# A change to a kernel

A Trainium2 kernel in raw Bass. Each change is traced through the code before it is run; then its result is given, and at the end why.

## The inputs

From the reference program:

~~~python
D_MODEL = 1024
BATCH = 1
SEQ = 128
DEPTH = 1
DEC_BATCH = 1
DEC_SEQ = 512
PAST_LEN = 256
GRID_W = 64
D_ATTN = D_MODEL // 2
HEAD_DIM = 64
N_HEADS_A = D_ATTN // HEAD_DIM
WIN_ROWS = 8
WIN_COLS = 16
D_POOL = D_MODEL // 4
POOL_WINDOWS = (2, 4, 8, 16)
POOL_GROUP_DIM = D_POOL // len(POOL_WINDOWS)
D_CONV = D_MODEL // 4
CONV_WIDTH = 31
D_MIX = D_ATTN + D_POOL + D_CONV
D_IN = 3 * D_ATTN + D_POOL + 2 * D_CONV
N_EXPERTS = 16
N_GROUPS = 4
EXPERTS_PER_GROUP = N_EXPERTS // N_GROUPS
TOP_K = 2
D_FF = 512
EPS = 1e-6
kernel_name = "hybrid_natten_pool_conformer_moe_diffusion_step"
_drawn_inputs = setup_inputs
def setup_inputs(seed: int = 0) -> dict:
    key = jax.random.key(seed)
    ks = jax.random.split(key, 32)
    def nrm(k, shape, s):
        return jax.random.normal(k, shape, jnp.float32) * s
    return {
        "x_prompt": nrm(ks[0], (BATCH, SEQ, D_MODEL), 1.0),
        "x_sample": nrm(ks[1], (DEC_BATCH, DEC_SEQ, D_MODEL), 1.0),
        "cache_k": nrm(ks[2], (DEC_BATCH, DEPTH, PAST_LEN, N_HEADS_A, HEAD_DIM), 1.0),
        "cache_v": nrm(ks[3], (DEC_BATCH, DEPTH, PAST_LEN, N_HEADS_A, HEAD_DIM), 1.0),
        "c": nrm(ks[4], (DEC_BATCH, D_MODEL), 1.0),
        "c_ctx": nrm(ks[5], (D_MODEL,), 1.0),
        "w_ada": nrm(ks[6], (DEPTH, D_MODEL, 6 * D_MODEL), 0.5 * D_MODEL ** -0.5),
        "b_ada": nrm(ks[7], (DEPTH, 6 * D_MODEL), 0.02),
        "norm1_g": 1.0 + nrm(ks[8], (DEPTH, D_MODEL), 0.1),
        "norm2_g": 1.0 + nrm(ks[9], (DEPTH, D_MODEL), 0.1),
        "w_in": nrm(ks[10], (DEPTH, D_MODEL, D_IN), D_MODEL ** -0.5),
        "w_out": nrm(ks[11], (DEPTH, D_MIX, D_MODEL), D_MIX ** -0.5),
        "rpb": nrm(ks[12], (DEPTH, N_HEADS_A, 2 * WIN_ROWS - 1, 2 * WIN_COLS - 1), 0.1),
        "pool_w": nrm(ks[13], (DEPTH, len(POOL_WINDOWS), POOL_GROUP_DIM, POOL_GROUP_DIM), POOL_GROUP_DIM ** -0.5),
        "pool_scale": 1.0 + nrm(ks[14], (DEPTH, D_POOL), 0.1),
        "conv_w": nrm(ks[15], (DEPTH, CONV_WIDTH, D_CONV), CONV_WIDTH ** -0.5),
        "conv_b": nrm(ks[16], (DEPTH, D_CONV), 0.02),
        "conv_ln_g": 1.0 + nrm(ks[17], (DEPTH, D_CONV), 0.1),
        "conv_ln_b": nrm(ks[18], (DEPTH, D_CONV), 0.02),
        "conv_pw_w": nrm(ks[19], (DEPTH, D_CONV, D_CONV), D_CONV ** -0.5),
        "conv_pw_b": nrm(ks[20], (DEPTH, D_CONV), 0.02),
        "w_router": nrm(ks[21], (D_MODEL, N_EXPERTS), D_MODEL ** -0.5),
        "b_router": nrm(ks[22], (N_EXPERTS,), 0.01),
        "moe_w_gate": nrm(ks[23], (DEPTH, N_EXPERTS, D_MODEL, D_FF), D_MODEL ** -0.5),
        "moe_w_up": nrm(ks[24], (DEPTH, N_EXPERTS, D_MODEL, D_FF), D_MODEL ** -0.5),
        "moe_w_down": nrm(ks[25], (DEPTH, N_EXPERTS, D_FF, D_MODEL), D_FF ** -0.5),
        "final_g": 1.0 + nrm(ks[26], (D_MODEL,), 0.1),
    }
def setup_inputs(seed=0):
    import zlib
    import numpy as np
    out = dict(_drawn_inputs(seed))
    spreads = {}
    factors = {'cache_k': 3.01,
     'rpb': 8.0,
     'pool_scale': 2.688,
     'conv_b': 6.061,
     'conv_ln_g': 2.879,
     'conv_ln_b': 6.258,
     'conv_pw_b': 8.0}
    for name, (base, spread) in spreads.items():
        noise = np.random.default_rng([zlib.crc32(name.encode()), seed]).standard_normal(out[name].shape)
        drawn = base * np.exp(spread * noise) if base else spread * noise
        out[name] = __import__('jax').numpy.asarray(drawn.astype(out[name].dtype))
    for name, factor in factors.items():
        out[name] = (out[name] * factor).astype(out[name].dtype)
    return out
~~~

## The kernel

This version passes the check below. Parts that the changes do not touch are left out, as marked.

~~~python
from contextlib import ExitStack
import numpy as np
import concourse.bass as bass
from concourse import mybir
from concourse.alu_op_type import AluOpType as ALU
ACT = mybir.ActivationFunctionType
F32 = mybir.dt.float32
U32 = mybir.dt.uint32
I32 = mybir.dt.int32
AX = mybir.AxisListType
P = 128
D = 1024
KD = D // P
NCTX = 128
NLAT = 512
NTOK = NLAT + NCTX
TT = NTOK // P
# ... lines 18 to 23 left out
NE, NG, EPG = 16, 4, 4
# ... lines 25 to 37 left out
EXTRA = 32
WIDE = 2
VISIT = [0, 1, 12, 2, 6, 7, 13, 3, 8, 9, 14, 4, 10, 11, 15, 5]
def held(c):
    return P if c > 96 else 96 if c > 64 else 64
def most_overflow():
    left, n = 2 * NTOK, 0
    for least in sorted(c + 1 + EXTRA * (p == WIDE) for p, c in enumerate(CAP)) + [P] * (2 * NTOK // P):
        if left < least:
            return n
        left, n = left - least, n + 1
MAXOV = most_overflow()
MAXOV += MAXOV % 2
NT = NE + MAXOV + 2
# ... lines 52 to 58 stand in the diff
CO, _o = {}, 0
for _n, _w in CW:
    CO[_n] = (_o, _o + _w)
    _o += _w
# ... lines 63 to 111 left out
def fill_plan(evacuation):
    plan = [(("vec",), "D")]
# ... lines 114 to 135 left out
    for i in range(1, TT + LAG):
        if 1 < i < TT:
            plan.append((("wo", i, 0), "D"))
        if i >= LAG:
            plan += [(("hT", i - LAG, 0), "A"), (("hT", i - LAG, 1), "A")]
        if i < TT:
            plan.append((("wo", i, 1), "D"))
        if i >= TT:
# ... lines 144 to 150 stand in the diff
STEPS = PAIRS + 3
BESIDE = {0: [("pw", 0)], 1: [("pw", 1)], 2: [("pwc",)], 3: [("ada", 9)], 4: [("adT", 9)], 15: [("modT",)],
          PAIRS + 1: [("Sc", 0), ("Sc", 1)], PAIRS + 2: [("wo", 0, 0)]}
PLAN = fill_plan(False)
TAKEN = fill_plan(True)
NTH = {key: n for n, (key, _) in enumerate(PLAN)}
# ... lines 157 to 176 left out
def build(nc, t):
    ctx = ExitStack()
    def sb(name, shape, dt=F32):
# ... lines 180 to 182 left out
    bank = [ctx.enter_context(nc.psum_tensor(f"bank{i}", [P, 512], F32)) for i in range(8)]
# ... lines 184 to 186 left out
    rb = sb("rb", [P, 16952])
    rc = sb("rc", [P, KD * NTOK])
    re = sb("re", [P, 5440])
# ... lines 190 to 193 left out
    adr = sb("adr", [P, P])
    mod = sb("mod", [P, 6, 2, KD])
# ... lines 196 to 203 left out
    wts = sb("wts", [P, 2, TT])
# ... lines 205 to 207 left out
    def K(name):
        return cst[:, CO[name][0]:CO[name][1]]
    def V(name):
        return (vecT if name in dict(VR) else cwT)[:, VO[name][0]:VO[name][0] + VO[name][1]]
    ident = K("ident")
    hT = ra[:, :].rearrange("p (k n) -> p k n", k=KD)
    bc = ra[:, 0:4096].rearrange("p (b n) -> p b n", b=4)
# ... lines 215 to 227 left out
    pts = cuts[11].rearrange("p (b n) -> p b n", b=2)
    hT0 = cuts[9].rearrange("p (k n) -> p k n", k=KD)
    ckr = cuts[10][:, 0:1024].rearrange("p (j n) -> p j n", j=2)
    odd = rb[:, 0:12288].rearrange("p (q n) -> p q n", q=3)
# ... lines 232 to 240 stand in the diff
    junk = re[:, 2048:3072]
    junk2 = ra[:, 4096:5120]
    e0, e1, e2, e3 = 2 * LC, 2 * LC + 2 * NTOK, 2 * LC + 2 * NTOK + 2 * NACC, 2 * LC + 4 * NTOK + 2 * NACC
    yc = re[:, 0:e0].rearrange("p (m n) -> p m n", m=2)
    sg = re[:, e0:e1].rearrange("p (m n) -> p m n", m=2)
    acc = re[:, e1:e2].rearrange("p (m n) -> p m n", m=2)
# ... lines 247 to 254 left out
    yo = re[:, 0:2048].rearrange("p (b n) -> p b n", b=2)
    gs = re[:, 2048:3072].rearrange("p (b n) -> p b n", b=2)
    hidT = re[:, 3072:4096].rearrange("p (b f n) -> p b f n", b=2, f=FC)
    wset = [[slots[:, s, :] for s in EVEN], [odd[:, q, :] for q in range(3)]]
    fy = slots[:, :, :].rearrange("p a b -> p (a b)")[:, 0:2 * TT * D].rearrange("p (c k n) -> p c k n", c=TT, k=2)
# ... lines 260 to 267 stand in the diff
    S = {n: sem(n) for n in """cst_in rest_in w3_in vec_in cw_in small_in poolw_in cachek_in cachev_in rpb_in rpad_out rwin_out raw_in bc_in bc2_in
        psum_full evac_a evac_d cond_zero cond_ready ssq_ready ms_ready sqrt_ready xn_ready mod_ready h_ready h0_ready
# ... lines 270 to 277 stand in the diff
    w_odd = [sem(f"w_odd{i}") for i in range(3)]
    x_in = [sem(f"x_in{i}") for i in range(TT)]
    h2_out = [sem(f"h2_out{i}") for i in range(2)]
    xg_in = [sem(f"xg_in{i}") for i in range(2)]
    y_out = [sem(f"y_out{i}") for i in range(2)]
    fy_in = [sem(f"fy_in{i}") for i in range(TT)]
    def chained(eng, name):
        n = [0]
        def link(ins):
            n[0] += 1
            ins.then_inc(S[name], 1)
            eng.wait_ge(S[name], n[0])
        return link
    def filled(eng, *key):
        eng.wait_ge(S["psum_full"], NTH[key] + 1)
        return bank[BANK[key]]
    def emptied(eng, *key):
        eng.wait_ge(S["evac_a" if WHO[key] == "A" else "evac_d"], TURN[key])
# ... lines 296 to 303 left out
    def ge(eng, s, n):
        if not (isinstance(n, int) and n <= 0):
            eng.wait_ge(S[s] if isinstance(s, str) else s, n)
# ... lines 307 to 320 left out
    def turn(i, b):
        return 2 * i + b if isinstance(i, int) else NE
    def place(n):
        return VISIT[n] if n < NE else n
# ... lines 325 to 336 left out
    def y_stored(i, b):
        if isinstance(i, int):
            return stored(b, 2 * i + b) + 16 * max(0, i - NE // 2)
        return i * 16 + (stored(b, NE) - 16 * (NE // 2))
    block = ctx.enter_context(nc.Block())
    @block.sync
    def _(sp):
        sp.dma_start(cst[:, 0:P], t["consts"][:, 0:P]).then_inc(S["cst_in"], 16)
        for n, (key, _) in enumerate(LOADS):
# ... lines 346 to 363 left out
            if kind == "ada":
                src = t["w_ada"][0].rearrange("(k p) n -> p k n", p=P)[:, :, 512 * j:512 * j + 512]
            elif kind == "in":
                src = t["w_in"][0].rearrange("(k p) n -> p k n", p=P)[:, :, 512 * j:min(512 * j + 512, 2304)]
            else:
                src = t["w_out"][0].rearrange("(k p) n -> p k n", p=P)[:, 4 * j:4 * j + 4, :]
            if n == 13:
# ... lines 371 to 374 left out
                for c in (96, 64):
                    at_q = [q for q in range(NE) if held(CAP[q]) == c]
                    rest = t["yd"][at_q[0] * P:(at_q[-1] + 1) * P, :].rearrange("(q p) n -> p q n", p=P)[c:P]
                    sp.dma_start(rest, cuts[11][0:P - c, :].unsqueeze(1).to_broadcast([P - c, len(at_q), D])).then_inc(
                        S["zeros_out"], 16)
            k, w = src.shape[1], src.shape[2]
            if key == ("in", 3):
                dst = slots[:, SLOT[n], :].rearrange("p (k n) -> p k n", k=KD)
                sp.dma_start(dst[:, 0:2], src[:, 0:2]).then_inc(S["w3_in"], 16)
                sp.dma_start(dst[:, 2:KD], src[:, 2:KD]).then_inc(w_slot[SLOT[n]], 16)
                continue
            sp.dma_start(slots[:, SLOT[n], 0:k * w].rearrange("p (k n) -> p k n", k=k), src).then_inc(w_slot[SLOT[n]], 16)
# ... lines 387 to 394 left out
        for q in range(3):
            sp.wait_ge(S["psum_full"], NTH[LOADS[NLOAD - 3 + q][1]] + 1)
            load(0, q, 0)
            if q == 0:
                emptied(sp, "aT", 4)
                load(1, 0, 1)
                for r in (1, 2):
                    src = t["w_ada"][0].rearrange("(k p) n -> p k n", p=P)[:, :, 512 * (9 + r):512 * (10 + r)]
                    sp.dma_start(odd[:, r, :].rearrange("p (k n) -> p k n", k=KD), src).then_inc(w_odd[r], 16)
        for r in (1, 2):
            sp.wait_ge(S["psum_full"], NTH["ada", 9 + r] + 1)
            if r == 2:
                for b in range(2):
# ... lines 408 to 415 stand in the diff
                if isinstance(tile, int) and tile == WTILE:
                    sp.wait_ge(S["more_y_evac"], 1)
                    for q in range(4):
                        sp.dma_start(t["yd"][MORE * P:MORE * P + EXTRA, 256 * q:256 * q + 256],
                                     yo2[32 * q:32 * q + 32, :]).then_inc(S["more_out"], 16)
                return
            row = place(tile) * P
            for h in range(2):
                sp.dma_start(t["yd"][row:row + 64, 512 * h:512 * h + 512],
                             yo[64 * h:64 * h + 64, b, 0:512]).then_inc(y_out[b], 16)
            if held(cap(tile)) == 96:
                for q in range(4):
                    sp.dma_start(t["yd"][row + 64:row + 96, 256 * q:256 * q + 256],
                                 yo[32 * q:32 * q + 32, b, 512:768]).then_inc(y_out[b], 16)
        for tile in range(NE - 2):
# ... lines 431 to 433 left out
            at_n = 1 + MAXOV + place(tile + 2) - 2
            e = sp.value_load(oi[0:1, at_n:at_n + 1], min_val=0, max_val=NE - 1)
            sp.wait_ge(S["gu_full"], tile * 4 + 2)
            load(b, 0, e)
            sp.wait_ge(S["gu_full"], tile * 4 + 4)
            load(b, 1, e)
            sp.wait_ge(S["y_full"], tile * 2 + 2)
# ... lines 441 to 443 left out
        def load_more(b, tile, n):
            at_n = slice(n + 1, n + 2) if isinstance(n, int) else bass.ds(n + 1, 1)
            e = sp.value_load(oi[0:1, at_n], min_val=0, max_val=NE - 1)
            sp.wait_ge(S["gu_full"], tile * 4 + 2)
            load(b, 0, e)
            sp.wait_ge(S["gu_full"], tile * 4 + 4)
            load(b, 1, e)
            sp.wait_ge(S["y_full"], tile * 2 + 2)
# ... lines 452 to 482 left out
    def _(act):
        link = chained(act, "act_chain")
        sc = nc.scalar
        def evac(out, in_, func=ACT.Copy, last=True, **kw):
            ins = sc.activation(out, in_, func, **kw)
            if last:
                ins.then_inc(S["evac_a"], 1)
        o = 0
        for name, rows in VR:
            src = t[name]
            if len(src.shape) == 2:
                src = src[0]
# ... lines 495 to 607 left out
        for m in range(2):
            evac(mT[:, 4 + m, NLAT:NTOK], b[:, m * P:(m + 1) * P], ACT.Identity, last=m == 1,
                 scale=V("pool_scale")[:, m:m + 1])
# ... lines 611 to 680 left out
        def xt_out(i, b):
            c = cap(turn(i, b))
            act.wait_ge(S["xt_full"], i * 4 + (2 * b + 1))
            ge(act, "gu_full", i * 8 + (4 * b - 4))
            sc.activation(xt[:, b, 0:4, 0:c], bank[0][:, :].rearrange("p (k n) -> p k n", k=4)[:, :, 0:c],
                          ACT.Copy).then_inc(S["xt_evac_a"], 1)
        def tiles(i, b):
            c = cap(turn(i, b))
            wide = turn(i, b) == WTILE
            n = c + EXTRA * wide
            ge(act, "hid_done", i * 4 + (2 * b - 2))
            for h in range(2):
                act.wait_ge(S["gu_full"], i * 8 + (4 * b + (2 if small(turn(i, b)) else h + 1)))
                if small(turn(i, b)):
                    sc.activation(gs[:, b, P * h:P * h + P], bank[2][:, P * h:P * h + P], ACT.Silu).then_inc(S["silu_done"], 1)
                    continue
                if wide:
                    sc.activation(gs2[:, 2 * h:2 * h + 2], halves(bank[2 + h], n)[:, :, P:n], ACT.Silu)
                sc.activation(halves(gs[:, b, 2 * c * h:], c), halves(bank[2 + h], n)[:, :, 0:c],
                              ACT.Silu).then_inc(S["silu_done"], 1)
            xt_out(i + b, 1 - b)
            if turn(i, b) == WTILE - 1:
# ... lines 703 to 711 stand in the diff
            if small(turn(i, b)):
                act.wait_ge(S["hidT_full"], smalls(turn(i, b)))
# ... lines 714 to 738 stand in the diff
    @block.vector
    def _(dve):
        link = chained(dve, "dve_chain")
        v = nc.vector
        def evac(out, in_):
            v.tensor_copy(out, in_).then_inc(S["evac_d"], 1)
# ... lines 745 to 753 left out
        def mean_of(i):
# ... lines 755 to 760 left out
            v.tensor_scalar(ss[:, 0, i:i + 1], ss[:, 0, i:i + 1], 1.0 / D, EPS, ALU.mult, ALU.add).then_inc(S["ms_ready"], 1)
# ... lines 762 to 827 left out
            emptied(dve, "S", 8 * tile + 7)
# ... lines 829 to 852 left out
        def add_mixed(i, hf):
# ... lines 854 to 856 left out
            cols = slice(512 * hf, 512 * hf + 512)
# ... lines 858 to 911 left out
        def beats(values, groups, out):
            w = 16 * groups
            mine = values.rearrange("p (g e) -> p g e", g=groups).unsqueeze(3).to_broadcast([P, groups, 4, 4])
# ... lines 915 to 949 left out
        ex, rk, ofs, jt, row, til, ov, tt_, sl = (q10[:, q] for q in range(9))
# ... lines 951 to 956 left out
        rank, rows = ranks[:, 0:n], ranks[:, n:]
# ... lines 958 to 963 left out
        v.tensor_tensor(firsthot, three(sel2[:, 0:n])[:, :, 0:2], K("tok").unsqueeze(2).to_broadcast([P, TT, 2]),
                        ALU.mult).then_inc(S["tiles_hot"], 1)
# ... lines 966 to 971 left out
        tab = room[:, 0:48].rearrange("p (t e) -> p t e", t=3)
# ... lines 973 to 1015 left out
        link(v.scalar_tensor_tensor(tt_, tt_, float(NE), bs, ALU.add, ALU.subtract))
        link(v.tensor_tensor(tt_, tt_, ov, ALU.mult))
        link(v.tensor_tensor(til, bs, tt_, ALU.add))
        link(v.tensor_scalar(ov, ov, -1.0, 1.0, ALU.mult, ALU.add))
        link(v.scalar_tensor_tensor(ov, rk, float(P), ov, ALU.is_ge, ALU.mult))
        link(v.scalar_tensor_tensor(row, ov, -float(P), row, ALU.mult, ALU.add))
# ... lines 1022 to 1032 stand in the diff
        tv = pa_[:, 64:64 + MAXOV * NE].rearrange("p (j e) -> p j e", j=MAXOV)
        jj = K("iota")[:, 0:MAXOV].unsqueeze(2).to_broadcast([P, MAXOV, NE])
        def row16(ap):
            return ap.unsqueeze(1).to_broadcast([P, MAXOV, NE])
# ... lines 1037 to 1048 left out
        for k in range(2):
            link(v.tensor_tensor(tmp, aff, hot[:, k], ALU.mult))
            link(v.tensor_reduce(wts[:, k, :], three(tmp), AX.X, ALU.add))
        link(v.tensor_tensor(pf[:, 1, 0:TT], wts[:, 0, :], wts[:, 1, :], ALU.add))
# ... lines 1053 to 1064 stand in the diff
            ge(dve, "gu_full", i * 8 + (4 * b - 4))
            v.tensor_copy(xt[:, b, 4:8, 0:c],
                          bank[1][:, :].rearrange("p (k n) -> p k n", k=4)[:, :, 0:c]).then_inc(S["xt_evac_d"], 1)
# ... lines 1068 to 1074 stand in the diff
        def tiles(i, b):
            c = cap(turn(i, b))
            wide = turn(i, b) == WTILE
            n = c + EXTRA * wide
            ge(dve, "y_full", i * 4 + (2 * b - 2))
            for h in range(2):
                dve.wait_ge(S["silu_done"], i * 4 + (2 * b + h + 1))
                dve.wait_ge(S["gu_full"], i * 8 + (4 * b + (4 if small(turn(i, b)) else h + 3)))
                if small(turn(i, b)):
                    cols = slice(P * h, P * h + P)
                    v.tensor_tensor(hid[:, b, cols], gs[:, b, cols], bank[3][:, cols], ALU.mult).then_inc(S["hid_done"], 1)
# ... lines 1086 to 1088 left out
                v.tensor_tensor(hidT[:, b, 2 * h:2 * h + 2, 0:c], halves(gs[:, b, 2 * c * h:], c),
                                halves(bank[6 + h], n)[:, :, 0:c], ALU.mult).then_inc(S["hid_done"], 1)
            if small(turn(i, b)):
                dve.wait_ge(S["hidT_full"], smalls(turn(i, b)))
                v.tensor_copy(hidT[:, b, 1:FC:2, 0:64],
# ... lines 1094 to 1109 stand in the diff
            v.tensor_scalar(ss[:, 0, c:c + 1], ss[:, 0, c:c + 1], 1.0 / D, EPS, ALU.mult, ALU.add).then_inc(S["ms3_ready"], 1)
        def inverse(c):
            dve.wait_ge(S["sqrt3_ready"], c + 1)
            v.reciprocal(ss[:, 2, c:c + 1], ss[:, 1, c:c + 1]).then_inc(S["rms3_ready"], 1)
        def finished(c):
# ... lines 1115 to 1138 stand in the diff
        finished(TT - 1)
    @block.gpsimd
    def _(pool):
        link = chained(pool, "pool_chain")
# ... lines 1143 to 1147 left out
        for name, rows in VR2:
            src = t[name]
            if len(src.shape) == 2:
                src = src[0]
            o = VO[name][0]
            pool.dma_start(cwrow[o:o + rows, :], src.rearrange("(a p) -> a p", p=P)).then_inc(S["cw_in"], 16)
# ... lines 1154 to 1164 left out
        g.memset(re[:, 0:e0], 0.0).then_inc(S["pads_ready"], 1)
        def modulation(vec, a=0, n=KD):
            emptied(pool, "adT", 2 * vec + (a + n) // 4 - 1)
            m = mod[:, vec, :, a:a + n]
            def both(rows):
# ... lines 1170 to 1185 left out
        flat = t["rwin"].rearrange("q h a w -> (q h a w)")
# ... lines 1187 to 1225 left out
        def row(vec, who):
            r = (2 * vec + who) * KD
            return t["modr"][r:r + KD, :].rearrange("a b -> (a b)").unsqueeze(0).to_broadcast([P, D])
# ... lines 1229 to 1241 left out
        pool.dma_start(t["modr"][0:48, :], mrow).then_inc(S["mrow_out"], 16)
        pool.wait_ge(S["mrow_out"], 16)
        for q, (vec, who) in enumerate(((0, 1), (0, 0), (2, 1), (1, 1))):
            pool.dma_start(bc[:, q, :], row(vec, who)).then_inc(S["bc_in"], 16)
        emptied(pool, "aT", 4)
        for q, vec in enumerate((2, 1)):
            pool.dma_start(bc2[:, q, :], row(vec, 0)).then_inc(S["bc2_in"], 16)
        for i in range(TT):
            if i < TT - 1:
                pool.wait_ge(S["hn_ready"], i + 1)
                g.tensor_tensor(h2[:, i % 2, :], h2[:, i % 2, :], bc[:, 3, :], ALU.add).then_inc(S["h2_ready"], 1)
                pool.wait_ge(S["h2_ready"], i + 1)
            else:
                pool.wait_ge(S["h2_last"], 1)
            pool.dma_start(t["h2d"][i * P:(i + 1) * P, :], h2[:, i % 2, :]).then_inc(h2_out[i % 2], 16)
        def gate_rows():
# ... lines 1258 to 1265 stand in the diff
            c, at_n = P, bass.ds(tile, 1)
            if isinstance(tile, int):
                c, at_n = cap(tile), slice(place(tile), place(tile) + 1)
            g.tensor_copy(gi[:, b:b + 1], ridx[:, at_n]).then_inc(S["gi_ready"], 1)
            pool.wait_ge(S["gi_ready"], tile - 1)
            pool.sem_inc(S["gi_seen"], 1)
            g.indirect_dma_start(xg[0:c, b, :], None, t["h2d"],
                                 bass.IndirectOffsetOnAxis(ap=gi[0:c, b:b + 1], axis=0)).then_inc(xg_in[b], 16)
        modulation(5)
        for b in range(2):
# ... lines 1276 to 1287 stand in the diff
        def overflow(i, b):
            tiles(i, b)
            pool.wait_ge(xg_in[b], i * 16 + 32)
# ... lines 1291 to 1295 left out
        for c in range(TT):
            for k in range(2):
                g.indirect_dma_start(fy[:, c, k, :], None, t["yd"],
                                     bass.IndirectOffsetOnAxis(ap=slot_u[:, k, c:c + 1], axis=0)).then_inc(fy_in[c], 16)
        pool.wait_ge(S["vcache_out"], 16)
    @block.tensor
    def _(pe):
        mm = nc.tensor.matmul
        def take(*key):
            if PRIOR[key] is not None:
                emptied(pe, *PRIOR[key])
            return bank[BANK[key]]
        def give(ins):
            ins.then_inc(S["psum_full"], 1)
# ... lines 1310 to 1477 left out
        def score(pair):
            tile, m = pair // 4, pair % 4
            rows = [slice(64 * u, 64 * u + 64) for u in range(2)]
# ... lines 1481 to 1537 left out
        def logits(last):
            b = take("lgT", last)
            for k in range(KD):
                for q in (k % 4,) if last else range(4):
                    tok = slice((TT - 1) * P, TT * P) if last else slice(q * P, (q + 1) * P)
# ... lines 1543 to 1583 left out
        pe.wait_ge(S["tiles_hot"], 1)
        for e in range(2):
            b = take("first", e)
            pe.wait_ge(S["rows_hot"], e + 1)
# ... lines 1588 to 1593 stand in the diff
            b = take("table")
            pe.wait_ge(S["tiles_hot"], 2)
# ... lines 1596 to 1602 stand in the diff
                pe.wait_ge(xg_in[b], i * 16 + 16)
                ge(pe, "xt_evac_a", i * 2 + b)
                ge(pe, "xt_evac_d", i * 2 + b)
            c = cap(turn(i, b))
            for q in range(4):
                ins = nc.tensor.transpose(bank[hf][:, q * P:q * P + c], xg[0:c, b, 4 * hf + q:D:KD], ident[0:c, 0:c])
            ins.then_inc(S["xt_full"], 1)
# ... lines 1610 to 1615 left out
        def gate_up(q, w, rows, n):
            parts = 1 if n >= P else 2
            m = P // parts
            for h in range(2):
# ... lines 1620 to 1625 left out
                ins.then_inc(S["gu_full"], 1)
        def gate_up_small(to, w, rows):
            for k in range(KD):
                for h in range(2):
                    ins = mm(to[64 * h:64 * h + 64, 0:256], rows[:, k, 0:64], w[:, k, 256 * h:256 * h + 256],
                             start=k == 0, stop=k == KD - 1)
                    if k == KD - 1:
                        ins.then_inc(S["gu_full"], 1)
# ... lines 1634 to 1653 left out
        def tiles(i, b):
            c = cap(turn(i, b))
            wide = turn(i, b) == WTILE
            rows = xt[:, b, :, :]
            n = c + EXTRA * wide
            w = weights(i, b, 0)
            pe.wait_ge(S["xt_evac_a"], i * 2 + (b + 1))
            pe.wait_ge(S["xt_evac_d"], i * 2 + (b + 1))
            if wide:
                pe.wait_ge(S["more_xt_evac"], 1)
            if turn(i, b) == WTILE + 1:
                pe.wait_ge(S["more_y_evac"], 1)
            if small(turn(i, b)):
                gate_up_small(bank[2], w, rows)
                gate_up_small(bank[3], weights(i, b, 1), rows)
            else:
                gate_up(2, w, rows, n)
# ... lines 1671 to 1687 stand in the diff
                    ins = nc.tensor.transpose(bank[6 + h][:, 0:P], hid[:, b, P * h:P * h + P], ident)
                ins.then_inc(S["hidT_full"], 1)
            xT(i + b, 1 - b, 1)
            if turn(i, b) == WTILE - 1:
                pe.wait_ge(S["xt_evac_a"], i * 2 + (b + 2))
                pe.wait_ge(S["more_in"], 16)
                for q in range(KD):
                    ins = nc.tensor.transpose(bank[0][:, EXTRA * q:EXTRA * q + EXTRA], xg2[:, q:D:KD],
                                              ident[0:EXTRA, 0:EXTRA])
# ... lines 1697 to 1703 stand in the diff
                pe.wait_ge(S["sel_evac_d"], 1)
            ht = hidT[:, b]
            def later():
                if small(turn(i, b)):
# ... lines 1708 to 1715 stand in the diff
                pe.wait_ge(S["hid_done"], i * 4 + (2 * b + 1))
            if held(c) == P:
                down_rows(0, wd, ht, later).then_inc(S["y_full"], 1)
                if wide:
                    down_quarters(bank[2], wd, hidT2).then_inc(S["more_y"], 1)
                down_rows(1, wd, ht, None).then_inc(S["y_full"], 1)
            elif held(c) == 96:
                down_halves(bank[4], wd, ht, 0, 512, (0, 1, 2, 3), later).then_inc(S["y_full"], 1)
                down_quarters(bank[5], wd, ht[:, :, 64:96]).then_inc(S["y_full"], 1)
            else:
                down_halves(bank[4], wd, ht, 0, 256, (0, 2, 1, 3), later).then_inc(S["y_full"], 1)
                down_halves(bank[5], wd, ht, 256, 256, (0, 2, 1, 3), None).then_inc(S["y_full"], 1)
        for hf in range(2):
# ... lines 1729 to 1748 stand in the diff
        "w_out", "rpb", "pool_w", "pool_scale", "conv_w", "conv_b", "conv_ln_g", "conv_ln_b", "conv_pw_w",
        "conv_pw_b", "w_router", "b_router", "moe_w_gate", "moe_w_up", "moe_w_down", "final_g"]
_OUTS = [("y_prompt", (1, NCTX, D)), ("y_sample", (1, NLAT, D)), ("new_k", (1, 1, NCTX, H, DH)),
         ("new_v", (1, 1, NCTX, H, DH))]
_SCRATCH = [("h2d", (NTOK, D)), ("yd", (BIG * P, D)), ("modr", (64, P)), ("rpad", (120, 48)), ("rwin", (8, H, 8, 48))]
# ... lines 1754 to 1763 left out
    for name, shape in _OUTS:
        t[name] = nc.dram_tensor(f"out_{name}", shape, F32, kind="ExternalOutput").ap()
    for name, shape in _SCRATCH:
# ... lines 1767 to 1770 left out
~~~

## The check

Each version is built for the chip and then run in the instruction-level simulator with its race detector on. The run must end, and the outputs must be finite and agree with the reference within bounds. A version can fail by a data race, a semaphore race, a deadlock, NaN or inf, wrong values, a read of memory that it has not written, or a refusal by the build. The simulator fills memory that was never written with NaN and refuses most reads of bytes that still belong to an earlier tile.

## Change 1, to the kernel above

~~~diff
--- before.py
+++ after.py
@@ -52,7 +52,7 @@
 MORE = NE + MAXOV
 BIG = MORE + 1
 WTILE = VISIT.index(WIDE)
-FIRST = 2
+FIRST = 3
 RING = 6
 CW = [("ident", P), ("tri", P), ("ones", P), ("iota", P), ("tok", TT), ("tie", 16),
       ("edge", 32), ("invw", 2), ("mask", 3 * 256), ("thr", 8), ("fold", 16), ("caps", NE - 2)]
@@ -144,7 +144,7 @@
             plan += [(("lgT", i - TT), "A"), (("lg", i - TT), "A")]
     for j in (10, 11):
         plan += [(("ada", j), "A"), (("adT", j), "A")]
-    plan += [(("rank",), "D"), (("first", 0), "D"), (("first", 1), "D"), (("table",), "D"), (("gateT",), "A")]
+    plan += [(("rank",), "D"), (("first", 0), "D"), (("first", 1), "D"), (("gateT",), "A"), (("table",), "D")]
     return plan
 LAG = 2
 PAIRS = 2 * H
@@ -232,9 +232,8 @@
     bc2 = rb[:, 12288:14336].rearrange("p (b n) -> p b n", b=2)
     h2 = rb[:, 14336:16384].rearrange("p (b n) -> p b n", b=2)
     rowhot = rb[:, 12288:12288 + 10 * P].rearrange("p (b n) -> p b n", b=10)
-    tilehot = rb[:, 13568:13568 + 10 * NT].rearrange("p (b n) -> p b n", b=10)
+    tilehot = rb[:, 15616:15616 + 20 * NT].rearrange("p (b s n) -> p b s n", b=10, s=2)
     firsthot = rb[:, 14100:14110].rearrange("p (a e) -> p a e", e=2)
-    before = rb[:, 13568 + 10 * NT:13568 + 10 * NT + (TT + 1) * NE]
     up, s1, s2 = (rc[:, i * 2 * LP:(i + 1) * 2 * LP].rearrange("p (m n) -> p m n", m=2) for i in range(3))
     mT = rc[:, :].rearrange("p (k n) -> p k n", k=KD)
     xn = re[:, 0:2048].rearrange("p (b n) -> p b n", b=2)
@@ -260,8 +259,14 @@
     xg2 = ra[0:EXTRA, 3072:4096]
     gs2, hidT2 = (ra[:, o:o + P].rearrange("p (f n) -> p f n", f=FC) for o in (4352, 4608))
     yo2 = ra[:, 4736:4992]
-    diag = rb[:, 14336:14336 + 2 * TT * P].rearrange("p (k c n) -> p k c n", k=2, c=TT)
+    g_half = rb[:, 14336:15360].rearrange("p (s n) -> p s n", s=2)
+    tabs = rb[:, 15360:15360 + 6 * NT + 2]
+    tab_row, tab_half, tab_quarter = (tabs[:, 2 * NT * q:2 * NT * q + 2 * NT].rearrange("p (s n) -> p s n", s=2)
+                                      for q in range(3))
+    tab_more = tabs[:, 6 * NT:6 * NT + 2]
     picked = rb[:, 15616:15616 + NTOK]
+    g_quarter = rb[:, 16256:16768].rearrange("p (s n) -> p s n", s=2)
+    scale = re[:, 4096:5120]
     ylast = ra[:, 3072:4096]
     pa_, pb_ = ra[:, 4096:4416], ra[:, 4416:4736]
     rw = re[:, 5120:5440]
@@ -270,8 +275,8 @@
         pads_ready rpad_ready ones_ready tap_done df_ready sq_ready sd_ready yn_ready
         act_ready bm_ready smax_done pv_done spread_ready mixed_ready o_free expc_done mrow_out kcache_out vcache_out
         ssq2_ready ms2_ready sqrt2_ready hn_ready h2_ready h2_last tiles_hot rows_hot route_ready ridx_ready oi_ready
-        xt_full xt_evac_a xt_evac_d gu_full silu_done hid_done hidT_full hidT_evac_a hidT_evac_d y_full y_evac_a y_evac_d bcend_in
-        sel_ready sel_full sel_evac_a sel_evac_d diag_ready sum_ready x2_ready ssq3_ready ms3_ready sqrt3_ready rms3_ready out_ready out_done
+        xt_full xt_evac_a xt_evac_d gu_full silu_done hid_done hidT_full hidT_evac_a hidT_evac_d y_full y_left y_right bcend_in
+        sel_ready sel_full sel_evac_a sel_evac_d tab_ready scale_ready sum_ready x2_ready ssq3_ready ms3_ready sqrt3_ready rms3_ready out_ready out_done
         more_in more_xt more_xt_evac more_y more_y_evac more_out
         zeros_ready zeros_out moe_stored over_stored gi_seen xg_seen gi_ready dve_chain pool_chain act_chain""".split()}
     w_slot = [sem(f"w_slot{i}") for i in range(3)]
@@ -408,8 +413,8 @@
                     sp.wait_ge(xg_in[b], 16)
             load(1, r, 1)
         def store(b, tile):
-            sp.wait_ge(S["y_evac_a"], tile + 1)
-            sp.wait_ge(S["y_evac_d"], tile + 1)
+            sp.wait_ge(S["y_left"], tile + 1)
+            sp.wait_ge(S["y_right"], tile + 1)
             if not isinstance(tile, int) or held(cap(tile)) == P:
                 row = place(tile) * P if isinstance(tile, int) else tile * P
                 sp.dma_start(t["yd"][bass.ds(row, P), :], yo[:, b, :]).then_inc(y_out[b], 16)
@@ -703,9 +708,6 @@
                 act.wait_ge(S["more_xt"], 1)
                 sc.activation(xt[:, 1 - b, :, P:P + EXTRA], bank[0][:, 0:256].rearrange("p (k n) -> p k n", k=KD),
                               ACT.Copy).then_inc(S["more_xt_evac"], 1)
-            if turn(i, b) == 0:
-                b_ = filled(act, "gateT")
-                evac(adr[0:16, :], b_[0:16, 0:P])
             if turn(i, b) == 1:
                 act.wait_ge(S["sel_full"], 1)
                 sc.activation(picked[:, 0:512], bank[4][:, :], ACT.Copy).then_inc(S["sel_evac_a"], 1)
@@ -714,25 +716,15 @@
                 ge(act, "y_full", i * 4 + (2 * b - 2))
                 sc.activation(hidT[:, b, 0:FC:2, 0:64], bank[6][:, 0:P].rearrange("p (f n) -> p f n", f=2),
                               ACT.Copy).then_inc(S["hidT_evac_a"], 1)
-            act.wait_ge(S["y_full"], i * 4 + (2 * b + 1))
-            ge(act, y_out[b], y_stored(i, b))
-            w = 256 if held(c) == 64 else 512
-            if turn(i, b) == NE - 1:
-                sc.activation(ylast[:, 0:512], bank[4][:, :], ACT.Copy).then_inc(S["y_evac_a"], 1)
-                act.wait_ge(S["y_full"], 2 * NE)
-                sc.activation(ylast[:, 512:D], bank[5][:, :], ACT.Copy).then_inc(S["y_evac_d"], 1)
-            else:
-                sc.activation(yo[:, b, 0:w], bank[4][:, 0:w], ACT.Copy).then_inc(S["y_evac_a"], 1)
-            if wide:
-                act.wait_ge(S["more_y"], 1)
-                sc.activation(yo2, bank[2][:, 0:256], ACT.Copy).then_inc(S["more_y_evac"], 1)
+        b = filled(act, "gateT")
+        evac(adr[0:16, :], b[0:16, 0:P])
         xt_out(0, 0)
         act.wait_ge(S["xt_full"], 2)
         sc.activation(xt[:, 0, 4:8, 0:P], bank[1][:, :].rearrange("p (k n) -> p k n", k=4), ACT.Copy).then_inc(S["xt_evac_d"], 1)
         over_tiles(act, tiles)
         sc.activation(ss[:, 1, 0:1], ss[:, 1, 0:1], ACT.Sqrt)
         for d in range(TT):
-            act.wait_ge(S["x2_ready"], d + 1)
+            act.wait_ge(S["x2_ready"], 2 * d + 2)
             sc.activation(fy[:, d, 1, :], x[:, d, :], ACT.Square, accum_out=ss[:, 0, d:d + 1]).then_inc(S["ssq3_ready"], 1)
             act.wait_ge(S["ms3_ready"], d + 1)
             sc.activation(ss[:, 1, d:d + 1], ss[:, 0, d:d + 1], ACT.Sqrt).then_inc(S["sqrt3_ready"], 1)
@@ -1022,11 +1014,13 @@
         link(v.scalar_tensor_tensor(til, ov, float(MORE - WIDE), til, ALU.mult, ALU.add))
         link(v.scalar_tensor_tensor(sl, til, float(P), row, ALU.mult, ALU.add))
         link(v.tensor_copy(slot_u[:, :, :], sl))
-        th = tilehot.rearrange("p (k c) n -> p k c n", k=2)
+        th = tilehot.rearrange("p (k c) s n -> p k c s n", k=2)[:, :, :, 1]
+        for b in range(2):
+            dve.wait_ge(h2_out[b], 16 * (3 - b))
         link(v.tensor_tensor(th, K("iota")[:, 0:NT].unsqueeze(1).unsqueeze(1).to_broadcast([P, 2, TT, NT]),
                              til.unsqueeze(3).to_broadcast([P, 2, TT, NT]), ALU.is_equal))
-        v.tensor_tensor(th, th, K("tok").unsqueeze(1).unsqueeze(3).to_broadcast([P, 2, TT, NT]),
-                        ALU.mult).then_inc(S["tiles_hot"], 1)
+        v.tensor_tensor(tilehot.rearrange("p (k c) s n -> p k c s n", k=2)[:, :, :, 0], th,
+                        K("tok").unsqueeze(1).unsqueeze(3).to_broadcast([P, 2, TT, NT]), ALU.mult)
         rows_of(row)
         names = room[:, 968:968 + 1 + MAXOV + 14]
         link(v.tensor_copy(names[:, 0:1], upto[:, 15:16]))
@@ -1053,12 +1047,11 @@
         link(v.reciprocal(pf[:, 1, 8:8 + TT], pf[:, 1, 0:TT]))
         for k in range(2):
             link(v.tensor_tensor(wts[:, k, :], wts[:, k, :], pf[:, 1, 8:8 + TT], ALU.mult))
-        for b in range(2):
-            dve.wait_ge(h2_out[b], 16 * (3 - b))
-        v.tensor_tensor(diag, ident.unsqueeze(1).unsqueeze(1).to_broadcast([P, 2, TT, P]),
-                        wts[:, :, :].unsqueeze(3).to_broadcast([P, 2, TT, P]), ALU.mult).then_inc(S["diag_ready"], 1)
+        v.tensor_tensor(th, th, wts[:, :, :].unsqueeze(3).to_broadcast([P, 2, TT, NT]), ALU.mult).then_inc(S["tiles_hot"], 1)
         b = filled(dve, "table")
         evac(ridx[:, 2:NT], b[:, 2:NT])
+        v.tensor_scalar(tab_row[:, 0], b[:, 0:NT], float(NLAT), None, ALU.is_ge)
+        v.tensor_copy(tab_row[:, 1], b[:, NT:2 * NT]).then_inc(S["tab_ready"], 1)
         def xt_out(i, b):
             c = cap(turn(i, b))
             dve.wait_ge(S["xt_full"], i * 4 + (2 * b + 2))
@@ -1068,7 +1061,6 @@
         def selection():
             mine = ov
             link(v.tensor_scalar(mine, til, float(VISIT[-1]), None, ALU.is_equal))
-            link(v.tensor_tensor(mine, mine, wts[:, :, :], ALU.mult))
             hots = rowhot.rearrange("p (k i) n -> p k i n", k=2)
             link(v.tensor_tensor(hots, hots, mine.unsqueeze(3).to_broadcast([P, 2, TT, P]), ALU.mult))
             v.tensor_tensor(hots[:, 0], hots[:, 0], hots[:, 1], ALU.add).then_inc(S["sel_ready"], 1)
@@ -1094,16 +1086,49 @@
                               bank[7][:, 0:P].rearrange("p (f n) -> p f n", f=2)).then_inc(S["hidT_evac_d"], 1)
             if turn(i, b) == 1:
                 dve.wait_ge(S["sel_full"], 1)
+                link(v.tensor_copy(tabs[:, 2 * NT:6 * NT + 2], bank[5][:, P:P + 4 * NT + 2]))
                 v.tensor_copy(picked[:, 512:NTOK], bank[5][:, 0:P]).then_inc(S["sel_evac_d"], 1)
             xt_out(i + b, 1 - b)
             if turn(i, b) == 0:
                 selection()
-            if turn(i, b) == NE - 1:
-                return
+            if turn(i, b) == 0:
+                dve.wait_ge(S["bcend_in"], 16 * 8)
+                dve.wait_ge(S["tab_ready"], 1)
+                for rows in (bc, g_half, g_quarter):
+                    link(v.tensor_tensor(rows[:, 0], rows[:, 0], rows[:, 1], ALU.subtract))
+            at_n = place(turn(i, b)) if turn(i, b) < NE else i * 2 + b
+            left, right = {P: ((tab_row, bc, 512),) * 2, 96: ((tab_half, g_half, 512), (tab_quarter, g_quarter, 256)),
+                           64: ((tab_half, g_half, 256),) * 2}[held(c)]
+            def gates(to, tab, rows, n):
+                return v.scalar_tensor_tensor(scale[:, to:to + n], rows[:, 0, 0:n], tab_at(tab, 0), rows[:, 1, 0:n],
+                                              ALU.mult, ALU.add)
+            def tab_at(tab, s):
+                return tab[:, s, bass.ds(at_n, 1)]
+            ge(dve, "y_left", i * 2 + b)
+            ge(dve, "y_right", i * 2 + b)
+            if held(c) == 96:
+                gates(0, *left)
+                gates(512, *right).then_inc(S["scale_ready"], 1)
+            else:
+                gates(0, left[0], left[1], 2 * left[2]).then_inc(S["scale_ready"], 1)
+            dve.wait_ge(S["scale_ready"], i * 2 + (b + 1))
+            out = ylast if turn(i, b) == NE - 1 else yo[:, b, :]
+            dve.wait_ge(S["y_full"], i * 4 + (2 * b + 1))
+            ge(dve, y_out[b], y_stored(i, b))
+            w = left[2]
+            v.scalar_tensor_tensor(out[:, 0:w], bank[4][:, 0:w], tab_at(left[0], 1), scale[:, 0:w],
+                                   ALU.mult, ALU.mult).then_inc(S["y_left"], 1)
+            if wide:
+                dve.wait_ge(S["y_left"], WTILE + 1)
+                link(v.scalar_tensor_tensor(scale[:, 0:256], g_quarter[:, 0, :], tab_more[:, 0:1], g_quarter[:, 1, :],
+                                            ALU.mult, ALU.add))
+                dve.wait_ge(S["more_y"], 1)
+                v.scalar_tensor_tensor(yo2, bank[2][:, 0:256], tab_more[:, 1:2], scale[:, 0:256],
+                                       ALU.mult, ALU.mult).then_inc(S["more_y_evac"], 1)
             dve.wait_ge(S["y_full"], i * 4 + (2 * b + 2))
-            ge(dve, y_out[b], y_stored(i, b))
-            a, w = {P: (512, 512), 96: (512, 256), 64: (256, 256)}[held(c)]
-            v.tensor_copy(yo[:, b, a:a + w], bank[5][:, 0:w]).then_inc(S["y_evac_d"], 1)
+            n = right[2]
+            v.scalar_tensor_tensor(out[:, w:w + n], bank[5][:, 0:n], tab_at(right[0], 1), scale[:, w:w + n],
+                                   ALU.mult, ALU.mult).then_inc(S["y_right"], 1)
         over_tiles(dve, tiles)
         def mean_square(c):
             dve.wait_ge(S["ssq3_ready"], c + 1)
@@ -1115,24 +1140,20 @@
             dve.wait_ge(S["rms3_ready"], c + 1)
             v.scalar_tensor_tensor(fy[:, c, 1, :], x[:, c, :], ss[:, 2, c:c + 1], bc[:, 2, :],
                                    ALU.mult, ALU.mult).then_inc(S["out_ready"], 1)
-        dve.wait_ge(S["bcend_in"], 16 * 3)
-        for c in range(FIRST):
-            dve.wait_ge(fy_in[c], 32)
-            link(v.tensor_scalar(fy[:, c, 1, :], fy[:, c, 1, :], wts[:, 1, c:c + 1], None, ALU.mult))
-            link(v.scalar_tensor_tensor(fy[:, c, 0, :], fy[:, c, 0, :], wts[:, 0, c:c + 1], fy[:, c, 1, :], ALU.mult, ALU.add))
-            link(v.tensor_tensor(fy[:, c, 0, :], fy[:, c, 0, :], bc[:, 0, :], ALU.mult))
-            link(v.tensor_tensor(x[:, c, :], x[:, c, :], fy[:, c, 0, :], ALU.add))
         for c in range(TT):
+            if c < FIRST:
+                dve.wait_ge(fy_in[c], 32)
+                for k in range(2):
+                    link(v.tensor_tensor(x[:, c, :], x[:, c, :], fy[:, c, k, :], ALU.add))
             if c >= 1:
                 mean_square(c - 1)
             for hf in range(2):
                 dve.wait_ge(S["sum_ready"], 2 * c + hf + 1)
                 cols = slice(512 * hf, 512 * hf + 512)
-                link(v.tensor_tensor(fy[:, c, 0, cols], bank[(2, 6, 0)[c % 3] + hf][:, :], bc[:, 0 if c < 4 else 1, cols], ALU.mult))
+                v.tensor_tensor(x[:, c, cols], x[:, c, cols], bank[(2, 6, 0)[c % 3] + hf][:, :],
+                                ALU.add).then_inc(S["x2_ready"], 1)
             if c >= 1:
                 inverse(c - 1)
-            v.tensor_tensor(x[:, c, :], x[:, c, :], fy[:, c, 0, :], ALU.add).then_inc(S["x2_ready"], 1)
-            if c >= 1:
                 finished(c - 1)
         mean_square(TT - 1)
         inverse(TT - 1)
@@ -1258,8 +1279,14 @@
             emptied(pool, "gateT")
             pool.dma_start(t["modr"][48:64, :], adr[0:16, :]).then_inc(S["mrow_out"], 16)
             pool.wait_ge(S["mrow_out"], 32)
-            for q, src in enumerate((row(3, 1), row(3, 0), t["final_g"].rearrange("(a n) -> a n", a=1).to_broadcast([P, D]))):
-                pool.dma_start(bc[:, q, :], src).then_inc(S["bcend_in"], 16)
+            both = t["modr"][48:64, :].rearrange("(s a) b -> s (a b)", s=2)
+            for to, parts in ((bc[:, 0:2, :], 1), (g_half, 2), (g_quarter, 4)):
+                m, w = P // parts, D // parts
+                for h in range(parts):
+                    pool.dma_start(to[m * h:m * h + m], both[:, w * h:w * h + w].unsqueeze(0).to_broadcast([m, 2, w])).then_inc(
+                        S["bcend_in"], 16)
+            pool.dma_start(bc[:, 2, :], t["final_g"].rearrange("(a n) -> a n", a=1).to_broadcast([P, D])).then_inc(
+                S["bcend_in"], 16)
         pool.wait_ge(h2_out[0], 16 * 3)
         pool.wait_ge(h2_out[1], 16 * 2)
         def gather(b, tile):
@@ -1276,12 +1303,11 @@
             emptied(pool, "first", b)
             g.indirect_dma_start(xg[:, b, :], None, t["h2d"],
                                  bass.IndirectOffsetOnAxis(ap=ridx[:, b:b + 1], axis=0)).then_inc(xg_in[b], 16)
+        gate_rows()
         emptied(pool, "table")
         def tiles(i, b):
             pool.wait_ge(S["xt_full"], i * 4 + (2 * b + 2))
             gather(b, i * 2 + (2 + b))
-            if turn(i, b) == 1:
-                gate_rows()
             if turn(i, b) == WTILE - 2:
                 g.indirect_dma_start(xg2, None, t["h2d"],
                                      bass.IndirectOffsetOnAxis(ap=ridx[0:EXTRA, MORE:MORE + 1], axis=0)).then_inc(S["more_in"], 16)
@@ -1588,6 +1614,9 @@
             for q in range(TT):
                 ins = mm(b[:, 0:2], rowhot[:, e * TT + q, :], firsthot[:, q, :], start=q == 0, stop=q == TT - 1)
             give(ins)
+        b = take("gateT")
+        pe.wait_ge(S["mod_ready"], 8)
+        give(nc.tensor.transpose(b[0:16, 0:P], mod[:, 5, :, :].rearrange("p s k -> p (s k)"), ident))
         keep_warm(12)
         emptied(pe, "first", 1)
         def table():
@@ -1596,7 +1625,8 @@
             for q in range(10):
                 if q % TT == 0:
                     pe.wait_ge(S["rows_hot"], q // TT + 3)
-                ins = mm(b[:, 0:NT], rowhot[:, q, :], tilehot[:, q, :], start=q == 0, stop=q == 9)
+                ins = mm(b[:, 0:2 * NT], rowhot[:, q, :], tilehot[:, q, :, :].rearrange("p s n -> p (s n)"),
+                         start=q == 0, stop=q == 9)
             give(ins)
         def xT(i, b, hf):
             if hf == 0:
@@ -1671,17 +1701,22 @@
                 gate_up(6, weights(i, b, 1), rows, n)
             if turn(i, b) == 0:
                 table()
-                b_ = take("gateT")
-                pe.wait_ge(S["mod_ready"], 8)
-                give(nc.tensor.transpose(b_[0:16, 0:P], mod[:, 5, :, :].rearrange("p s k -> p (s k)"), ident))
             xT(i + b, 1 - b, 0)
             if turn(i, b) == 1:
                 pe.wait_ge(S["sel_ready"], 1)
-                pe.wait_ge(S["y_evac_a"], 1)
-                pe.wait_ge(S["y_evac_d"], 1)
+                pe.wait_ge(S["y_left"], 1)
+                pe.wait_ge(S["y_right"], 1)
                 for q in range(4):
                     nc.tensor.transpose(bank[4][:, q * P:(q + 1) * P], rowhot[:, q, :], ident)
-                nc.tensor.transpose(bank[5][:, 0:P], rowhot[:, 4, :], ident).then_inc(S["sel_full"], 1)
+                nc.tensor.transpose(bank[5][:, 0:P], rowhot[:, 4, :], ident)
+                flat = tabs[:, 0:2 * NT]
+                for o, rows, n, vals in ((0, slice(0, 64), 2, flat), (2 * NT, slice(64, 96), 4, flat),
+                                         (4 * NT, slice(0, EXTRA), 4, flat[:, MORE:2 * NT:NT])):
+                    m = P // n
+                    for h in range(n):
+                        ins = mm(bank[5][m * h:m * h + m, P + o:P + o + vals.shape[1]], ident[:, rows], vals,
+                                 start=True, stop=True)
+                ins.then_inc(S["sel_full"], 1)
             if small(turn(i, b)):
                 for h in range(2):
                     pe.wait_ge(S["hid_done"], i * 4 + (2 * b + h + 1))
@@ -1697,7 +1732,7 @@
                 ins.then_inc(S["more_xt"], 1)
             wd = weights(i, b, 2)
             if turn(i, b) == 0:
-                emptied(pe, "table")
+                pe.wait_ge(S["tab_ready"], 1)
                 emptied(pe, "gateT")
             if turn(i, b) == 1:
                 pe.wait_ge(S["sel_evac_a"], 1)
@@ -1708,8 +1743,8 @@
                     pe.wait_ge(S["hidT_evac_d"], smalls(turn(i, b)))
                 else:
                     pe.wait_ge(S["hid_done"], i * 4 + (2 * b + 2))
-            ge(pe, "y_evac_a", i * 2 + b)
-            ge(pe, "y_evac_d", i * 2 + b)
+            ge(pe, "y_left", i * 2 + b)
+            ge(pe, "y_right", i * 2 + b)
             if small(turn(i, b)):
                 pe.wait_ge(S["hidT_evac_a"], smalls(turn(i, b)))
             else:
@@ -1729,20 +1764,19 @@
             xT(0, 0, hf)
         keep_warm(4)
         over_tiles(pe, tiles)
-        pe.wait_ge(S["diag_ready"], 1)
         keep_warm(4)
         for c in range(TT):
             if c >= FIRST:
                 pe.wait_ge(fy_in[c], 32)
             if c >= 2:
-                pe.wait_ge(S["x2_ready"], max(1, c - 2))
+                pe.wait_ge(S["x2_ready"], max(2, 2 * c - 4))
             for hf in range(2):
                 cols = slice(512 * hf, 512 * hf + 512)
                 to = bank[(2, 6, 0)[c % 3] + hf]
                 for q in range(2) if c >= FIRST else ():
-                    mm(to[:, :], diag[:, q, c, :], fy[:, c, q, cols], start=q == 0, stop=False)
+                    mm(to[:, :], ident, fy[:, c, q, cols], start=q == 0, stop=False)
                 if c == 0:
-                    pe.wait_ge(S["y_evac_d" if hf else "y_evac_a"], NE)
+                    pe.wait_ge(S["y_right" if hf else "y_left"], NE)
                 mm(to[:, :], picked[:, c * P:(c + 1) * P], ylast[:, cols], start=c < FIRST, stop=True).then_inc(S["sum_ready"], 1)
     ctx.close()
 _INS = ["x_prompt", "x_sample", "cache_k", "cache_v", "c", "c_ctx", "w_ada", "b_ada", "norm1_g", "norm2_g", "w_in",
~~~

### Trace

1. The diff, hunk by hunk.
- `FIRST` becomes 3. PLAN puts `gateT` before `table`.
- Views: `tilehot` moves to rb 15616 with two planes and `before` goes. `diag` gives way to `g_half` (14336..15360), `tabs` (15360, 6*NT+2 columns) and `g_quarter` (16256..16768). `scale` is re 4096..5120.
- Semaphores: `y_evac_a/d` become `y_left/y_right`; `diag_ready` goes; `tab_ready` and `scale_ready` come.
- SP `store` waits on the new names. ACT evacuates `gateT` before the tiles and loses all y copies; its final wait is `2 * d + 2`.
- DVE builds token and weight planes, tables and per-tile gates, and evacuates banks 4, 5 and 2 with scaling. The final sum goes straight into x.
- Pool runs `gate_rows` earlier, with eight DMAs on `bcend_in`.
- PE moves `gateT`, widens `table`, adds selection matmuls into bank 5, and uses `ident` in place of `diag`.

2. Space. `tilehot` covers 20*NT columns from 15616, and `g_quarter` starts 640 columns later, so NT <= 32 is needed. `CAP` is left out. `VISIT` and `held` suggest classes of 64, 96 and 128. If those are the caps, four of 64 and six of 96, the least loads are 4*65 = 260, 6*97 = 582, then 129 each: 260 + 582 + 3*129 = 1229 fits in 1280 and a fourth does not. That gives 13, rounded to 14, so NT = 32 and `tilehot` ends at exactly 16256. `tabs` then ends at 15554, below 15616. This is conditional on `CAP`, but the sizes agree.

3. Do the new views meet h2 (14336..16384) while its stores still read it? DVE now runs `dve.wait_ge(h2_out[b], 16 * (3 - b))`, that is 48 and 32, before its first `th` write. Chunks 0, 2, 4 and 1, 3 make those counts. Pool waits for the same 48 and 32 before `modulation(5)`, hence before `gate_rows`. Closed. `picked` covers `tilehot`; it is written after `sel_full`, and PE issued `table` earlier, with matmuls completing in order. Closed.

4. PSUM order. PE gives `first` 0, `first` 1, `gateT`, `table`, which matches PLAN. Are the banks safe? In the code before, both tables were live beside gate_up (2, 3, 6, 7) and xT (0, 1) and were guarded just before the writes to 4 and 5. A positional swap leaves both in that pair. The mapping is left out. Before the tile-0 down product PE waits `tab_ready` 1 and `emptied(pe, "gateT")`; `tab_ready` is on the last DVE read of the table bank.

5. Can the early `gateT` deadlock? PE waits `mod_ready` 8; Pool's `modulation(5)` needs `adT` and h2 stores only, and comes before Pool's waits on `first`. ACT then evacuates and Pool loads rows. DVE waits `bcend_in` 128 at turn 0; the DMAs number 1 + 2 + 4 + 1 = 8, so 128 is the full total. None depends on a tile. The wait for `tiles_hot` 2 in `table()` is met before DVE's `filled(dve, "table")`. No cycle.

6. Does the earlier rewrite of bc[:,0:3] collide with old readers? Pool reaches it after `emptied(pool, "first", 1)`, which DVE posts after its normalisation work; the PE logits precede `gateT`. Pool's own use was of bc[:,3], untouched. The location of `room` is left out, so a DVE scratch alias there cannot be tested.

7. Table values. Plane 1 is the tile hot, plane 0 is hot times `tok`, then plane 1 is multiplied by `wts`. `link` covers the first write, and later links separate the in-place product. Columns 0:NT give tokens and NT:2*NT weights. `is_ge` 512 marks context tokens.
`both` has s = 0 as rows 48..55 and s = 1 as rows 56..63; the old code used `row(3, 1)`, row 56, for c < 4. After subtraction the formula gives latent + flag * (context - latent). Correct sign.

8. Selection matmuls at turn 1. Bank 5 columns run P..P+4*NT+2, that is 128..258. Two copies of rows 0..63, four of rows 64..95 and four of rows 0..31 match the half and quarter layouts of `store`. `flat[:, MORE:2*NT:NT]` has two elements. Nothing accumulates, so `first_mm` clearing bits over the bank, as the Trainium skill's PSUM page describes, harms no sum and leaves the data of the earlier transpose. PE waits `y_left` and `y_right` 1 first; the down product waits `sel_evac_a` and `sel_evac_d`. The DVE copy into `tabs` is linked before its readers, which start at turn 2 (place 12).

9. DVE evacuation, by class.
- P: scale 0:1024, halves 512.
- 96: scale 0:512 from `g_half`, 512:768 from `g_quarter`.
- 64: scale 0:512, split 256 and 256.

`yo` offsets agree with `store`. Each stt has at most one PSUM input, legal on VectorE. The skill's VectorE page says DRAIN does not make a same-engine read-after-write safe; here `scale_ready` i*2+b+1 is waited, one increment per tile in either branch.
Wide turn 3: `y_left` 4 is waited before scale[0:256] is overwritten, the write is linked, and the right half still uses 512:1024. `more_y` is issued by PE between the two down products, so no cycle.

10. Loop trips. Turn 0: `y_left` >= 0 is skipped, `y_full` 1 and 2 are read, counts become 1. Turn 15: `ylast` written, `y_full` 31 and 32, counts 16; PE's wait for NE is met. For overflow, `at_n = i * 2 + b` matches the gathered tile number. The scalar pointer then has a register offset; the skill's pages do not say it is refused. This remains a build risk.

11. Does `selection` lose its weight? `ylast` now carries weight and gate, so a plain 0/1 `picked` is right. Its `til` and `ov` are used before the first `gates` call, so even a scratch alias with `scale` would be finished by then.

12. Final phase. x2_ready counts two per chunk. PE: c = 2 waits 2, c = 3 waits 2 (banks 2 and 3, chunk 0 read), c = 4 waits 4 (banks 6 and 7, chunk 1 read). ACT for d waits 2d+2, after both halves. For c < 3 DVE waits `fy_in[c]` 32 and links both additions; for c = 3 and 4 PE waits it. ACT overwrites fy[:,d,1] only after those reads: by link, or through `sum_ready` then `x2_ready`. `finished` reads x behind ACT's chain. `mean_square(c-1)` needs nothing later. Closed.

13. Removed ACT waits: `hidT` evacuation keeps `y_full`, xt keeps `gu_full`, gs keeps `hid_done`. yo reuse keeps `y_out` on DVE, before both halves.

14. Finding: no printed fault. The riskiest access is the rewrite of the h2 region by `tilehot`, `tabs` and the gate rows; `dve.wait_ge(h2_out[b], 16 * (3 - b))` and Pool's equal waits close it. What remains is unseen aliasing and the register-offset scalar. The forecast is a pass.

Verdict before the run: it passes the check (chance of passing: 77 in 100).

### Result

The version failed with a data race.

~~~text
PsumBankConflict: PSUM bank conflict (core 0): PE WRITE(bank0) and the earlier Activation READ(bank0) both use PSUM bank 0, partitions 0-31, and nothing orders them: the earlier instruction is Activation instruction #251 and engine PE is only synchronized with Activation instructions through #250.
Prior Instruction I-1371 : ACT Activation wait:S[gu_full]>=60 out=[dt.float32@rc_set+2048:[[5120, 128], [160, 4], [1, 128]]] in=[dt.float32@bank0_set:[[512, 128], [1, 512]], 0, 1, 0] func=ActivationFunctionType.Copy  update:S[xt_evac_a]++1
Current Instruction I-7423 :  PE Matmult wait:S[x2_ready]>=2 out=[dt.float32@bank0_set:[[512, 128], [1, 512]]] in=[dt.float32@ra_set+3072:[[5120, 128], [1, 512]], dt.float32@rb_set+15872:[[16952, 128], [1, 128]]] start_tensor_calc=True stop_tensor_calc=True tile_size=(128, 128) tile_position=(0, 0)  update:S[sum_ready]++1
~~~

## Trying a fix

PE's write is chunk 2's first matmul: `picked` starts at 15616, plus 256 is 15872, and `(2, 6, 0)[2]` is bank 0. The earlier Activation read waits `gu_full` 60 = 8*8 - 4, so it is `xt_out(8, 0)`, issued in turn 15 after the last Silu. No printed wait of PE's counts it unless an overflow tile follows.

Before, ACT's bank 4 copy came after that read, and PE waited `y_evac_a` NE. The change put that copy on DVE, so `y_left` NE, the stores and `x2_ready` 2 carry only DVE's progress.

PE needs ACT's progress past its tile loop. `ssq3_ready` 1 is ACT's, posted after that loop, so it also covers overflow, where a fixed `xt_evac_a` count would not. Bank 1 is read by DVE before `x2_ready`; chunks 3 and 4 inherit the wait.

~~~diff
--- before.py
+++ after.py
@@ -1771,4 +1771,5 @@
             if c >= 2:
                 pe.wait_ge(S["x2_ready"], max(2, 2 * c - 4))
+                pe.wait_ge(S["ssq3_ready"], 1)
             for hf in range(2):
                 cols = slice(512 * hf, 512 * hf + 512)
~~~

ACT posts `ssq3_ready` 1 with chunk 0's Square, after every `xt_out`, so the bank 0 read is ordered before PE's write. That Square needs only `x2_ready` 2, which PE's chunk 0 matmuls feed, so no cycle arises; later increments follow the counted one on ACT. No space or count changes. The remaining risk is a fault hidden behind this one in the final sum, or wrong values, since the outputs were not yet compared. Chance of passing: 82 in 100.

The patched version passed the check.

The pass confirms that PE needed ACT's progress, with no second fault in that run; the patched version was not run on a chip. The patch cures the fault. It gives up overlap of chunk 2's matmuls with chunk 0's Square. Waiting for `x2_ready` 3 at chunk 2 would carry the same order. "carry only DVE's progress" is too narrow: ACT work up to `silu_done` is carried too. The body of `over_tiles` is left out, so the claim that the wait covers an overflow rests on ACT's printed call of it, which stands ahead of the Square.

## Why change 1 failed

The deciding rule, in the Trainium skill's PSUM page, is that two engines on one bank and quadrant need an order. Before the change, ScalarE's strict FIFO put the prefetch read ahead of the increments that PE awaited for `ylast`. On a chip an overlap would raise `PSUM_COLLISION` and can spoil the read; whether the two overlap in time there was not run.

The trace in hindsight. Steps 10, 12 and 13 missed it. Step 10 closed "PE's wait for NE is met" by count alone, without asking which engine now increments. Step 12 checked reuse of banks 2, 3, 6 and 7 between chunks, rightly for chunks 3 and 4, but for chunk 2 it wrote only "c = 2 waits 2" and then "Closed"; chunk 2 writes banks 0 and 1, whose earlier users are in the tile loop.

Step 13 listed waits lost by ACT and found that "xt keeps `gu_full`", but that guards the write into `xt`, not the bank read. It did not ask what PE had learned about ACT from the removed increments. The next tile's `pe.wait_ge(S["xt_evac_a"], i * 2 + (b + 1))` acknowledges each prefetch; after turn 15 only an overflow tile could do so. The printed code showed this. Step 14's "no printed fault" was therefore false, and it named the wrong access as riskiest.

To carry over. When a semaphore's increment moves from one engine to another, list every earlier access of the old engine that its waiters relied on, above all the last prefetch of a loop, and find an order, by a wait already there or a new one, before each conflicting reuse of that memory, PSUM or SBUF.
